# Filling the pad columns of the pitched token rows in DRAM, and the count on the store semaphore

A Trainium2 kernel in raw Bass, reviewed for correctness before it was run.

## The reference

~~~python
import math
import jax, jax.numpy as jnp
from jax import lax
import numpy as np
D_MODEL = 1024
BATCH = 1
SEQ = 512
DEPTH = 1
MEM_LEN = 256
HEAD_DIM = 64
EPS = 1e-6
A_HEADS = 6
A_PATTERNS = ((128, 1), (512, 4), (2048, 16))
N_BUCKETS = 32
REL_MAX_DIST = 2048
B_HEADS = 4
B_KEY_DIM = 64
B_VAL_DIM = 96
B_CHUNK = 64
C_HEADS = 4
N_EXPERTS = 64
TOP_K = 8
N_GROUPS = 8
TOPK_GROUPS = 4
EXPERT_HIDDEN = 256
SHARED_HIDDEN = 256
ROUTED_SCALE = 2.5
MOE_BLOCK = 128
A_WIDTH = A_HEADS * HEAD_DIM
B_QK_WIDTH = B_HEADS * B_KEY_DIM
B_WIDTH = B_HEADS * B_VAL_DIM
C_WIDTH = C_HEADS * HEAD_DIM
N_BRANCHES = 3
IN_SPLITS = (A_WIDTH, A_WIDTH, A_WIDTH, B_QK_WIDTH, B_QK_WIDTH, B_WIDTH, B_WIDTH, C_WIDTH, N_BRANCHES * D_MODEL)
IN_WIDTH = sum(IN_SPLITS)
kernel_name = 'hybrid_dilated_hgrn2_memxattn_moe_block'
def split_cols(t, sizes):
    out, start = [], 0
    for s in sizes:
        out.append(t[..., start:start + s])
        start += s
    return out
def rmsnorm(t, g):
    tf = t.astype(jnp.float32)
    tf = tf * lax.rsqrt(jnp.mean(tf * tf, axis=-1, keepdims=True) + EPS)
    return (tf * g.astype(jnp.float32)).astype(t.dtype)
def t5_bucket(dist):
    d = dist.astype(jnp.int32)
    max_exact = N_BUCKETS // 2
    large = max_exact + (jnp.log(jnp.maximum(d, 1).astype(jnp.float32) / max_exact)
                         / math.log(REL_MAX_DIST / max_exact) * (N_BUCKETS - max_exact)).astype(jnp.int32)
    return jnp.where(d < max_exact, d, jnp.minimum(large, N_BUCKETS - 1))
def dilated_window_attention(q, k, v, rel_bias, window, dilation):
    B, S, H, E = q.shape
    w = window // dilation
    L = S // dilation
    nb = -(-L // w)
    Lp = nb * w
    def to_residue(t):
        t = t.reshape(B, L, dilation, H, E).transpose(0, 2, 3, 1, 4)
        return jnp.pad(t, ((0, 0), (0, 0), (0, 0), (0, Lp - L), (0, 0)))
    qs, ks, vs = to_residue(q), to_residue(k), to_residue(v)
    qb = qs.reshape(B, dilation, H, nb, w, E)
    def with_prev(t):
        tp = jnp.pad(t, ((0, 0), (0, 0), (0, 0), (w, 0), (0, 0)))
        return jnp.concatenate([tp[:, :, :, :Lp].reshape(B, dilation, H, nb, w, E),
                                t.reshape(B, dilation, H, nb, w, E)], axis=4)
    kb, vb = with_prev(ks), with_prev(vs)
    i = jnp.arange(w)[:, None]
    c = jnp.arange(2 * w)[None, :]
    steps = w + i - c
    in_band = (steps >= 0) & (steps <= w)
    blk = jnp.arange(nb)[:, None, None]
    valid = in_band[None] & ((blk > 0) | (c[None] >= w))
    bias = rel_bias.astype(jnp.float32)[t5_bucket(jnp.clip(steps, 0, w) * dilation)]
    bias = bias.transpose(2, 0, 1)
    logits = jnp.einsum('brhnie,brhnce->brhnic', qb, kb) + bias[None, None, :, None]
    logits = jnp.where(valid[None, None, None], logits, -jnp.inf)
    m = jnp.max(logits, axis=-1, keepdims=True)
    p = jnp.exp(logits - m)
    den = jnp.sum(p, axis=-1, keepdims=True)
    o = jnp.einsum('brhnic,brhnce->brhnie', p, vb) / den
    lse = (m + jnp.log(den))[..., 0]
    o = o.reshape(B, dilation, H, Lp, E)[:, :, :, :L].transpose(0, 3, 1, 2, 4).reshape(B, S, H, E)
    lse = lse.reshape(B, dilation, H, Lp)[:, :, :, :L].transpose(0, 3, 1, 2).reshape(B, S, H)
    return o, lse
def dilated_attention_branch(qa, ka, va, q_norm, k_norm, rel_bias):
    B, S, _ = qa.shape
    q = rmsnorm(qa.reshape(B, S, A_HEADS, HEAD_DIM), q_norm).astype(jnp.float32) * HEAD_DIM ** -0.5
    k = rmsnorm(ka.reshape(B, S, A_HEADS, HEAD_DIM), k_norm).astype(jnp.float32)
    v = va.reshape(B, S, A_HEADS, HEAD_DIM).astype(jnp.float32)
    outs, lses = [], []
    for window, dilation in A_PATTERNS:
        o, lse = dilated_window_attention(q, k, v, rel_bias, window, dilation)
        outs.append(o)
        lses.append(lse)
    wts = jax.nn.softmax(jnp.stack(lses, axis=0), axis=0)
    o = jnp.sum(jnp.stack(outs, axis=0) * wts[..., None], axis=0)
    return o.reshape(B, S, A_WIDTH).astype(qa.dtype)
def chunked_gated_recurrence(q, k, log_f, v):
    B, S, H, DK = q.shape
    DV = v.shape[-1]
    nc = S // B_CHUNK
    def chunks(t):
        return t.reshape(B, nc, B_CHUNK, H, t.shape[-1]).transpose(1, 0, 3, 2, 4)
    causal = jnp.tril(jnp.ones((B_CHUNK, B_CHUNK), bool))[:, :, None]
    def step(state, inp):
        qt, kt, gt, vt = inp
        b = jnp.cumsum(gt, axis=2)
        diff = jnp.where(causal, b[:, :, :, None, :] - b[:, :, None, :, :], -jnp.inf)
        scores = jnp.einsum('bhtk,bhsk,bhtsk->bhts', qt, kt, jnp.exp(diff))
        o = (jnp.einsum('bhts,bhsv->bhtv', scores, vt)
             + jnp.einsum('bhtk,bhkv->bhtv', qt * jnp.exp(b), state))
        b_last = b[:, :, -1:, :]
        state = (jnp.exp(b_last[:, :, 0, :])[..., None] * state
                 + jnp.einsum('bhsk,bhsv->bhkv', kt * jnp.exp(b_last - b), vt))
        return state, o
    state0 = jnp.zeros((B, H, DK, DV), jnp.float32)
    _, o = lax.scan(step, state0, (chunks(q), chunks(k), chunks(log_f), chunks(v)))
    return o.transpose(1, 0, 3, 2, 4).reshape(B, S, H, DV)
def hgrn2_branch(qb, fb, ib, og, lower_bound, out_norm):
    B, S, _ = qb.shape
    q = jax.nn.silu(qb.astype(jnp.float32)).reshape(B, S, B_HEADS, B_KEY_DIM) * B_KEY_DIM ** -0.5
    f = lower_bound + (1.0 - lower_bound) * jax.nn.sigmoid(fb.astype(jnp.float32))
    f = f.reshape(B, S, B_HEADS, B_KEY_DIM)
    k = 1.0 - f
    v = ib.astype(jnp.float32).reshape(B, S, B_HEADS, B_VAL_DIM)
    o = chunked_gated_recurrence(q, k, jnp.log(f), v)
    o = rmsnorm(o, out_norm.reshape(B_HEADS, B_VAL_DIM))
    o = o * jax.nn.silu(og.astype(jnp.float32)).reshape(B, S, B_HEADS, B_VAL_DIM)
    return o.reshape(B, S, B_WIDTH).astype(qb.dtype)
def memory_branch(qc, mem_n, w_mem_kv, q_norm, k_norm):
    B, S, _ = qc.shape
    M = mem_n.shape[1]
    km, vm = split_cols(mem_n @ w_mem_kv, (C_WIDTH, C_WIDTH))
    k = rmsnorm(km.reshape(B, M, C_HEADS, HEAD_DIM), k_norm).astype(jnp.float32)
    v = vm.reshape(B, M, C_HEADS, HEAD_DIM).astype(jnp.float32)
    q = rmsnorm(qc.reshape(B, S, C_HEADS, HEAD_DIM), q_norm).astype(jnp.float32) * HEAD_DIM ** -0.5
    p = jax.nn.softmax(jnp.einsum('bshe,bmhe->bhsm', q, k), axis=-1)
    o = jnp.einsum('bhsm,bmhe->bshe', p, v)
    return o.reshape(B, S, C_WIDTH).astype(qc.dtype)
def swiglu(t, w_up, w_down):
    gate, up = split_cols(t @ w_up, (w_down.shape[0], w_down.shape[0]))
    return (jax.nn.silu(gate) * up) @ w_down
def routed_experts(u, idx, wts, w_exp_up, w_exp_down):
    T, D = u.shape
    TK = T * TOP_K
    flat_e = idx.reshape(-1).astype(jnp.int32)
    order = jnp.argsort(flat_e).astype(jnp.int32)
    e_sorted = flat_e[order]
    counts = jnp.bincount(flat_e, length=N_EXPERTS).astype(jnp.int32)
    padded = (counts + MOE_BLOCK - 1) // MOE_BLOCK * MOE_BLOCK
    start = jnp.cumsum(counts) - counts
    pend = jnp.cumsum(padded)
    pstart = pend - padded
    dest = pstart[e_sorted] + jnp.arange(TK, dtype=jnp.int32) - start[e_sorted]
    n_blocks = -(-TK // MOE_BLOCK) + N_EXPERTS
    slot_of_row = jnp.full((n_blocks * MOE_BLOCK,), TK, jnp.int32).at[dest].set(order)
    block_expert = jnp.minimum(jnp.searchsorted(pend, jnp.arange(n_blocks, dtype=jnp.int32) * MOE_BLOCK,
                                                side='right'), N_EXPERTS - 1)
    tok_of_slot = jnp.concatenate([jnp.arange(TK, dtype=jnp.int32) // TOP_K, jnp.full((1,), T, jnp.int32)])
    w_of_slot = jnp.concatenate([wts.reshape(-1).astype(jnp.float32), jnp.zeros((1,), jnp.float32)])
    u_pad = jnp.concatenate([u, jnp.zeros((1, D), u.dtype)], axis=0)
    def step(acc, blk):
        slots = lax.dynamic_slice_in_dim(slot_of_row, blk * MOE_BLOCK, MOE_BLOCK)
        tok = tok_of_slot[slots]
        e = block_expert[blk]
        y = swiglu(u_pad[tok], w_exp_up[e], w_exp_down[e])
        return acc.at[tok].add(y.astype(jnp.float32) * w_of_slot[slots][:, None]), None
    acc, _ = lax.scan(step, jnp.zeros((T + 1, D), jnp.float32), jnp.arange(n_blocks, dtype=jnp.int32))
    return acc[:T]
def moe_ffn(u, w_router, router_bias, w_exp_up, w_exp_down, w_shared_up, w_shared_down):
    T = u.shape[0]
    per_group = N_EXPERTS // N_GROUPS
    s = jax.nn.sigmoid(u.astype(jnp.float32) @ w_router.astype(jnp.float32))
    choice = s + router_bias.astype(jnp.float32)
    group_score = jnp.sum(lax.top_k(choice.reshape(T, N_GROUPS, per_group), 2)[0], axis=-1)
    _, top_groups = lax.top_k(group_score, TOPK_GROUPS)
    group_mask = jnp.sum(jax.nn.one_hot(top_groups, N_GROUPS, dtype=jnp.float32), axis=1) > 0
    expert_mask = jnp.repeat(group_mask, per_group, axis=1)
    _, idx = lax.top_k(jnp.where(expert_mask, choice, -jnp.inf), TOP_K)
    w = jnp.take_along_axis(s, idx, axis=1)
    w = ROUTED_SCALE * w / jnp.sum(w, axis=-1, keepdims=True)
    routed = routed_experts(u, idx, w, w_exp_up, w_exp_down)
    shared = swiglu(u, w_shared_up, w_shared_down).astype(jnp.float32)
    return (routed + shared).astype(u.dtype)
def setup_inputs(seed: int = 0) -> dict:
    key = jax.random.key(seed)
    ks = jax.random.split(key, 24)
    f32 = jnp.float32
    def nrm(k, shape, scale):
        return jax.random.normal(k, shape, f32) * scale
    def gain(k, shape):
        return 1.0 + 0.02 * jax.random.normal(k, shape, f32)
    L = DEPTH
    return {
        'x': nrm(ks[0], (BATCH, SEQ, D_MODEL), 1.0),
        'mem': nrm(ks[1], (BATCH, MEM_LEN, D_MODEL), 1.0),
        'attn_norm_g': gain(ks[2], (L, D_MODEL)),
        'w_in': nrm(ks[3], (L, D_MODEL, IN_WIDTH), D_MODEL ** -0.5),
        'q_norm_a': gain(ks[4], (L, HEAD_DIM)),
        'k_norm_a': gain(ks[5], (L, HEAD_DIM)),
        'rel_bias': nrm(ks[6], (N_BUCKETS, A_HEADS), 0.1),
        'lb_logits': nrm(ks[7], (DEPTH + 1, B_QK_WIDTH), 0.5),
        'out_norm_b': gain(ks[8], (L, B_WIDTH)),
        'mem_norm_g': gain(ks[9], (L, D_MODEL)),
        'w_mem_kv': nrm(ks[10], (L, D_MODEL, 2 * C_WIDTH), D_MODEL ** -0.5),
        'q_norm_c': gain(ks[11], (L, HEAD_DIM)),
        'k_norm_c': gain(ks[12], (L, HEAD_DIM)),
        'w_branch_a': nrm(ks[13], (L, A_WIDTH, D_MODEL), A_WIDTH ** -0.5),
        'w_branch_b': nrm(ks[14], (L, B_WIDTH, D_MODEL), B_WIDTH ** -0.5),
        'w_branch_c': nrm(ks[15], (L, C_WIDTH, D_MODEL), C_WIDTH ** -0.5),
        'w_out': nrm(ks[16], (L, D_MODEL, D_MODEL), D_MODEL ** -0.5),
        'ffn_norm_g': gain(ks[17], (L, D_MODEL)),
        'w_router': nrm(ks[18], (L, D_MODEL, N_EXPERTS), D_MODEL ** -0.5),
        'router_bias': nrm(ks[19], (L, N_EXPERTS), 0.01),
        'w_exp_up': nrm(ks[20], (L, N_EXPERTS, D_MODEL, 2 * EXPERT_HIDDEN), D_MODEL ** -0.5),
        'w_exp_down': nrm(ks[21], (L, N_EXPERTS, EXPERT_HIDDEN, D_MODEL), EXPERT_HIDDEN ** -0.5),
        'w_shared_up': nrm(ks[22], (L, D_MODEL, 2 * SHARED_HIDDEN), D_MODEL ** -0.5),
        'w_shared_down': nrm(ks[23], (L, SHARED_HIDDEN, D_MODEL), SHARED_HIDDEN ** -0.5),
    }
def reference(x, mem, attn_norm_g, w_in, q_norm_a, k_norm_a, rel_bias, lb_logits, out_norm_b,
              mem_norm_g, w_mem_kv, q_norm_c, k_norm_c, w_branch_a, w_branch_b, w_branch_c, w_out,
              ffn_norm_g, w_router, router_bias, w_exp_up, w_exp_down, w_shared_up, w_shared_down):
    B, S, D = x.shape
    lower_bounds = jnp.cumsum(jax.nn.softmax(lb_logits.astype(jnp.float32), axis=0), axis=0)
    for layer in range(DEPTH):
        h = rmsnorm(x, attn_norm_g[layer])
        qa, ka, va, qb, fb, ib, og, qc, gate_pre = split_cols(h @ w_in[layer], IN_SPLITS)
        ya = dilated_attention_branch(qa, ka, va, q_norm_a[layer], k_norm_a[layer], rel_bias)
        yb = hgrn2_branch(qb, fb, ib, og, lower_bounds[layer], out_norm_b[layer])
        yc = memory_branch(qc, rmsnorm(mem, mem_norm_g[layer]), w_mem_kv[layer], q_norm_c[layer], k_norm_c[layer])
        g_a, g_b, g_c = split_cols(jax.nn.sigmoid(gate_pre), (D, D, D))
        mixed = (g_a * (ya @ w_branch_a[layer]) + g_b * (yb @ w_branch_b[layer])
                 + g_c * (yc @ w_branch_c[layer]))
        x = x + mixed @ w_out[layer]
        u = rmsnorm(x, ffn_norm_g[layer]).reshape(B * S, D)
        y = moe_ffn(u, w_router[layer], router_bias[layer], w_exp_up[layer], w_exp_down[layer],
                    w_shared_up[layer], w_shared_down[layer])
        x = x + y.reshape(B, S, D)
    return x
_drawn_inputs = setup_inputs
def setup_inputs(seed=0):
    import zlib
    import numpy as np
    out = dict(_drawn_inputs(seed))
    spreads = {}
    factors = {'q_norm_a': 3.409, 'mem_norm_g': 2.954, 'q_norm_c': 3.559}
    for name, (base, spread) in spreads.items():
        noise = np.random.default_rng([zlib.crc32(name.encode()), seed]).standard_normal(out[name].shape)
        drawn = base * np.exp(spread * noise) if base else spread * noise
        out[name] = __import__('jax').numpy.asarray(drawn.astype(out[name].dtype))
    for name, factor in factors.items():
        out[name] = (out[name] * factor).astype(out[name].dtype)
    return out
~~~

## The kernel before

This version passed the check below.

Parts that the change does not touch are left out, as marked.

~~~python
from contextlib import ExitStack
import numpy as np
import concourse.bass as bass
from concourse import mybir
F32 = mybir.dt.float32
F32R = mybir.dt.float32r
I32 = mybir.dt.int32
U32 = mybir.dt.uint32
ALU = mybir.AluOpType
ACT = mybir.ActivationFunctionType
AX = mybir.AxisListType
P = 128
D, T, M = 1024, 512, 256
KD, NT, NM = D // P, T // P, M // P
HD = 64
AW, BK, BV, CW = 6 * HD, 4 * HD, 4 * 96, 4 * HD
VD = 96
EPS = 1e-6
LEVELS = 7
E, FH = 64, 256
GROUPS, TOP_GROUPS, TOP_K = 8, 4, 8
ROUTED_SCALE = 2.5
MASKED = -1e30
SPAN = T + P
QA, KA, VA, QB, IB, OG, QC, GATES = 0, 384, 768, 1152, 1664, 2048, 2432, 2688
A_PAIRS, C_PAIRS = 3, 2
UNITS = 2 * NT
EARLY = 3 * KD - (A_PAIRS + C_PAIRS) * UNITS // 2
ROWS = 96
DMA_ENGINES = 16
SHARE = ROWS // DMA_ENGINES
PASSES = -(-T // ROWS)
TURN = 4
BLOCKS = 3
SLOTS, HIGHS = 12, 6
LEAD = 5
NO_TOKEN = 4096.0
PITCH = 9
PER = P // DMA_ENGINES
SETS = E // PER
TO_INT = 12582912.0
# ... lines 42 to 73 left out
def build(nc, io, out, const, u_dram, table_dram, debug=None):
    ctx = ExitStack()
    with ctx:
        u_pitched = nc.dram_tensor("u_pitched", (T * PITCH, D // (PITCH - 1)), F32).ap()
        u_units, u_rows = u_pitched, u_pitched.rearrange("(t n) d -> t (n d)", n=PITCH)
        def sem(name):
            return ctx.enter_context(nc.semaphore(name))
        words = 53200
        arena_base = -(-nc.sbuf_base // 32) * 32
        arena = ctx.enter_context(nc.sbuf_tensor("arena", [P, words], F32))
# ... lines 84 to 141 left out
        ffn_gain = at(bias_at + 1024, D)
        u_tok = at(gates_at + 4096, NT, D)
        s_hid = at(qa_at, NT, FH)
        ro = [at(ib_at + n * 256, NT, E) for n in range(16)]
# ... lines 146 to 171 left out
        fold = rounded("fold", logits_at + 2048, SHARE, ROWS)
        deal_more = at(logits_at + 2048 + SHARE * ROWS, TURN * DMA_ENGINES + PER)
        dealt_to = view(deal_more[:, 0:TURN * DMA_ENGINES], TURN, DMA_ENGINES)
        own = deal_more[:, TURN * DMA_ENGINES:TURN * DMA_ENGINES + PER]
        lo_hot = rounded("lo_hot", gates_at + 4096, NT, E, DMA_ENGINES)
        half_words = 2 * SETS * SHARE * 3 * PER
        hi_hot = [rounded(f"hi_hot{h}", o, 2 * SETS, SHARE * 3, PER)
                  for h, o in enumerate((bias_at, staging_at + 2 * D - half_words))]
        own_part = rounded("own_part", ib_at, SHARE, 3, E)
        slot_at = [ring_at + 2048 * n for n in (2, 3, 4, 5, 0, 1)] + [gates_at + 2048 * n for n in (0, 1, 4, 5)] + [x_at, x_at + 2048]
        raw = [at(o, 4, 512) for o in slot_at]
        low_part = [rounded(f"low{n}", o, 4, 512) for n, o in enumerate(slot_at)]
        high_part = [rounded(f"high{n}", o, 4, 512) for n, o in
                     enumerate((ka_at, ka_at + 2048, hT_at, hT_at + 2048, gates_at + 4096, gates_at + 6144))]
        gathered = at(staging_at, 2, D)
        y_out = at(logits_at, 2, D)
        gatheredT = rounded("gatheredT", bias_at, 2, 2, KD, ROWS)
        hidT = rounded("hidT", logits_at + 2048 + 768, 2, 2, 2 * ROWS)
        hid = at(qa_at, 2, FH)
        e_tanh = at(qa_at + 512, 2, FH)
        e_act = at(qa_at + 1024, 2, FH)
        most = small[:, 308:309]
        most_i = small[:, 309:310].bitcast(I32)
        rel = small[:, 312:318]
        eps = small[:, 298:299]
        ps = [ctx.enter_context(nc.psum_tensor(f"bank{n}", [P, 512], F32)) for n in range(8)]
        c_in = [sem(f"const_in{n}") for n in range(12)]
        x_in = [sem(f"x_in{t}") for t in range(NT)]
        mem_in = sem("mem_in")
        front_in = [sem(f"front_in{s}") for s in range(2)]
        front_high, front_low, front_used = map(sem, ("front_high", "front_low", "front_used"))
        f_done, f_high, f_low, gains_done, gains_out = map(sem, ("f_done", "f_high", "f_low", "gains_done", "gains_out"))
        table_out, hankel_in = sem("table_out"), sem("hankel_in")
        x_squared, x_rooted, x_normed, mem_normed = map(sem, ("x_squared", "x_rooted", "x_normed", "mem_normed"))
        unit_done, unit_out = sem("unit_done"), sem("unit_out")
        v_step = sem("v_step")
        lb_in_exp, lb_exp = sem("lb_in_exp"), sem("lb_exp")
        f_exp, f_ready, q_tanh, log_ready = map(sem, ("f_exp", "f_ready", "q_tanh", "log_ready"))
        diff_ready, expo_ready, kq_ready = map(sem, ("diff_ready", "expo_ready", "kq_ready"))
        level_done, level_taken = sem("level_done"), sem("level_taken")
        inc_done, state_ready = sem("inc_done"), sem("state_ready")
        qk_summed, qk_rooted = sem("qk_summed"), sem("qk_rooted")
        o_summed, o_rooted, og_tanh, c_summed, c_rooted = map(sem, ("o_summed", "o_rooted", "og_tanh", "c_summed", "c_rooted"))
        staged, pair_done, pair_out = map(sem, ("staged", "pair_done", "pair_out"))
        qk_done, max_ready, exp_done, pT_done, pT_out, pv_done, y_done = map(
            sem, ("qk_done", "max_ready", "exp_done", "pT_done", "pT_out", "pv_done", "y_done"))
        gate_done, gate_tanh, gate_out = map(sem, ("gate_done", "gate_tanh", "gate_out"))
        x_again, s_down_in = sem("x_again"), sem("s_down_in")
        yT_done, yT_high, yT_low, mix_done, mix_taken, mixed, mixT_high, mixT_low = map(
            sem, ("yT_done", "yT_high", "yT_low", "mix_done", "mix_taken", "mixed", "mixT_high", "mixT_low"))
        x1_done, x1_ready, x1_squared, x1_rooted, u_ready = map(sem, ("x1_done", "x1_ready", "x1_squared", "x1_rooted", "u_ready"))
        u_stored, uT_done, uT_high, uT_low, router_high, router_low = map(
            sem, ("u_stored", "uT_done", "uT_high", "uT_low", "router_high", "router_low"))
        r_done, r_tanh, r_turned, picked_ready, place_done, routed = map(sem, ("r_done", "r_tanh", "r_turned", "picked_ready", "place_done", "routed"))
        s_up, s_tanhed, s_hidden, s_hidT_done, s_hidT_out, s_down, out_ready, out_stored = map(
            sem, ("s_up", "s_tanhed", "s_hidden", "s_hidT_done", "s_hidT_out", "s_down", "out_ready", "out_stored"))
        raw_in = [sem(f"raw_in{s}") for s in range(SLOTS)]
        high_done, low_done, block_used = sem("high_done"), sem("low_done"), sem("block_used")
        place_split, hot_ready, set_done, own_ready, folded, index_ready = map(
            sem, ("place_split", "hot_ready", "set_done", "own_ready", "folded", "index_ready"))
        gather_in = [sem(f"gather_in{n}") for n in range(2)]
        gT_done, gT_high, gT_low = map(sem, ("gT_done", "gT_high", "gT_low"))
        tanh_done, act_ready, hid_ready, hidT_done, hidT_high, hidT_low = map(
            sem, ("tanh_done", "act_ready", "hid_ready", "hidT_done", "hidT_high", "hidT_low"))
        y_ready, added = map(sem, ("y_ready", "added"))
        groups = [("qf", QB, 512), ("qa", QA, AW), ("ka", KA, AW), ("va", VA, AW), ("ib", IB, BV), ("og", OG, BV),
                  ("kv", None, 2 * CW), ("qc", QC, CW)]
        G0, B0, O0, S0 = 16, 28, 32, 36
        def block_shape(w):
            if w < G0:
                return 4, groups[w // 2][2]
            return (8, 256) if w < O0 else (4, 512)
        def raw_block(w):
            a, b = block_shape(w)
            return view(front_raw[w % 2][:, 0:a * b], a, b)
        def split_block(w):
            a, b = block_shape(w)
            both = s_up_split[w - S0] if w >= S0 else front_split[w % 2]
            return [view(both[:, part, 0:a * b], a, b) for part in range(2)]
        tiles_of = {"kv": NM}
        plan = [("table", 0), ("table", 1), ("group", 0)] + [("bias", h) for h in range(6)]
        for g in range(1, len(groups)):
            plan += [("group", g), ("level", g - 1)]
        plan += [("level", LEVELS), ("kdT", 0), ("kdT", 1), ("increments", 0)] + [("o", c) for c in range(NT)]
        units = []
        for kind, k in plan:
            if kind == "group":
                units += [(groups[k][0], t) for t in range(tiles_of.get(groups[k][0], NT))]
            elif kind not in ("level", "increments"):
                units.append((kind, k))
        number = {u: n for n, u in enumerate(units)}
        token_major = {"qa": (qa, AW), "ka": (ka, AW), "va": (va, AW), "ib": (ib, BV), "og": (og, BV), "qc": (qc, CW)}
        def group_done(g):
            return number[groups[g][0], tiles_of.get(groups[g][0], NT) - 1] + 1
        def one(e):
            return slice(e, e + 1) if isinstance(e, int) else bass.ds(e, 1)
        def set_bank(g):
            return ps[(4, 7, 5)[g // 3]], 144 * (g % 3)
        def up_bank(t):
            return ps[t or 6]
        def score_at(c, h):
            return (c // 2 * 2 + h % 2) * 4 + c % 2 * 2 + h // 2
        def used(w):
            if w < G0:
                return (unit_done, group_done(w // 2)) if w % 2 else (front_used, w // 2 + 1)
            if w < B0:
                return gate_done, 2 * (w - G0) + 2
            if w < O0:
                return mix_done, 3 * (2 * (w - B0) + 2)
            return (x1_done, NT * ((w - O0) // 2 + 1)) if w % 2 else (front_used, G0 // 2 + (w - O0) // 2 + 1)
        block = ctx.enter_context(nc.Block())
        @block.sync
        def _(sp):
            for t in range(NT):
                sp.dma_start(x_tok[:, t, :], io["x"][0, t * P:(t + 1) * P, :]).then_inc(x_in[t], 16)
            for name, r0 in (("attn_norm_g", 0), ("mem_norm_g", 8), ("lb_logits", 20)):
                src = io[name].rearrange("a (k p) -> (a k) p", p=P)
                sp.dma_start(gain_rows[r0:r0 + src.shape[0], :], src).then_inc(c_in[2], 16)
            sp.dma_start(square[:, :, :], const["square"]).then_inc(c_in[0], 16)
            w_in = io["w_in"][0].rearrange("(k p) n -> p k n", p=P)
            w_kv = io["w_mem_kv"][0].rearrange("(k p) n -> p k n", p=P)
            w_branch = io["w_branches"].rearrange("(k p) n -> p k n", p=P)
            w_out = io["w_out"][0].rearrange("(k p) n -> p k n", p=P)
            w_sup = io["w_shared_up"][0].rearrange("(p k) n -> p k n", p=P)
            w_sdn = io["w_shared_down"][0].rearrange("(k p) n -> p k n", p=P)
            def load_block(w):
                if w >= 2:
                    sp.wait_ge(front_low, w - 1)
                if w < G0:
                    _, column, width = groups[w // 2]
                    k0 = 4 * (w % 2)
                    src = w_kv[:, k0:k0 + 4, :] if column is None else w_in[:, k0:k0 + 4, column:column + width]
                elif w < B0:
                    src = w_in[:, :, GATES + 256 * (w - G0):GATES + 256 * (w - G0 + 1)]
                elif w < O0:
                    src = w_branch[:, :, 256 * (w - B0):256 * (w - B0 + 1)]
                elif w < S0:
                    half, k0 = (w - O0) // 2, 4 * (w % 2)
                    src = w_out[:, k0:k0 + 4, half * 512:(half + 1) * 512]
                else:
                    src = w_sup[:, 4 * (w - S0):4 * (w - S0) + 4, :]
                sp.dma_start(raw_block(w), src).then_inc(front_in[w % 2], 16)
            sp.wait_ge(x_in[NT - 1], 16)
            load_block(0)
            sp.dma_start(mem[:, :, :], io["mem"][0].rearrange("(t p) d -> p t d", p=P)).then_inc(mem_in, 16)
            load_block(1)
            sp.wait_ge(unit_out, number["table", 1] + 1)
            sp.dma_start(table_dram, table[0:6, :]).then_inc(table_out, 16)
            sp.wait_ge(table_out, 16)
            for h in range(6):
                src = bass.AP(table_dram.tensor, h * SPAN, [[1, P], [1, T]])
                sp.dma_start(hankel[:, h, :], src).then_inc(hankel_in, 16)
            for w in range(2, G0 + 2):
                load_block(w)
            sp.dma_start(w_router[:, :, :], io["w_router"][0].rearrange("(p k) n -> p k n", p=P)).then_inc(c_in[10], 16)
            with sp.Fori(0, (B0 - G0) // 2 - 1) as i:
                for q in range(2):
                    sp.wait_ge(front_low, i * 2 + (G0 + q + 1))
                    src = w_in[:, :, bass.ds(i * 512 + (GATES + 256 * (q + 2)), 256)]
                    sp.dma_start(raw_block(G0 + q), src).then_inc(front_in[q], 16)
            for w in range(B0, O0):
                load_block(w)
            sp.wait_ge(gate_done, 3 * KD)
            sp.wait_ge(max_ready, A_PAIRS * UNITS)
            sp.dma_start(ffn_gain, bcast(io["ffn_norm_g"], P, D)).then_inc(c_in[11], 16)
            sp.dma_start(x_tok[:, :, :], io["x"][0].rearrange("(t p) d -> p t d", p=P)).then_inc(x_again, 16)
            sp.wait_ge(yT_done, KD)
            sp.dma_start(router_bias, bcast(io["router_bias"], P, E)).then_inc(c_in[9], 16)
            sp.dma_start(rs[:, 616:616 + NT * SETS], const["tokens"]).then_inc(c_in[9], 16)
            sp.dma_start(deal_in, const["deal"]).then_inc(c_in[9], 16)
            for w in range(O0, S0 + 2):
                load_block(w)
            for t in range(NT):
                sp.wait_ge(u_ready, t + 1)
                sp.dma_start(u_rows[t * P:(t + 1) * P, 0:D], u_tok[:, t, :]).then_inc(u_stored, 16)
            sp.wait_ge(x1_done, 2 * NT)
            sp.dma_start(s_down_w[:, :, :], w_sdn).then_inc(s_down_in, 16)
            up_src = io["w_exp_up"][0].rearrange("e (p j k) n -> p e j (k n)", p=P, j=2)
            dn_src = io["w_exp_down"][0].rearrange("e (p k) n -> p e (k n)", p=P)
            def load_expert(e, n, u0):
                for j in range(BLOCKS):
                    load_expert_block(e, n, j, u0)
            def load_expert_block(e, n, j, u0):
                s = (BLOCKS * n + j) % SLOTS
                if not isinstance(e, int):
                    sp.wait_ge(block_used, u0 + (BLOCKS + 2 - SLOTS if j == 2 else j - SLOTS + (n == 0)))
                elif not isinstance(u0, int):
                    sp.wait_ge(block_used, u0 - BLOCKS * n)
                elif s < 4:
                    sp.wait_ge(x1_done, 2 * NT)
                elif s < 6:
                    sp.wait_ge(front_low, S0 + s - 3)
                elif s < 10:
                    sp.wait_ge(s_up, NT)
                else:
                    sp.wait_ge(out_stored, 16 * NT)
                if j < 2:
                    sp.dma_start(raw[s].rearrange("p k n -> p (k n)"), up_src[:, e, j, :]).then_inc(raw_in[s], 16)
                else:
                    sp.dma_start(raw[s].rearrange("p k n -> p (k n)"), dn_src[:, e, :]).then_inc(raw_in[s], 16)
            load_expert(0, 0, 0)
            load_expert(1, 1, 3)
            load_expert(2, 2, 6)
            load_expert_block(3, 3, 0, 9)
            for t in range(NT):
                sp.wait_ge(out_ready, t + 1)
                sp.dma_start(out[0, t * P:(t + 1) * P, :], x_tok[:, t, :]).then_inc(out_stored, 16)
            load_expert_block(3, 3, 1, 9)
            load_expert_block(3, 3, 2, 9)
            with sp.Fori(1, E // TURN) as g:
                for n in range(TURN):
                    load_expert(g * TURN + n, n, g * (BLOCKS * TURN) + BLOCKS * n)
            sp.wait_ge(routed, 1)
            fullest = sp.value_load(most_i[0:1, 0:1], min_val=0, max_val=T)
            with sp.If(fullest > ROWS):
                with sp.Fori(1, PASSES) as r:
                    with sp.If(fullest > r * ROWS):
                        for n in range(TURN):
                            load_expert(n, n, r * (BLOCKS * E) + BLOCKS * n)
                        with sp.Fori(1, E // TURN) as g:
                            for n in range(TURN):
                                load_expert(g * TURN + n, n, r * (BLOCKS * E) + (g * (BLOCKS * TURN) + BLOCKS * n))
        @block.gpsimd
        def _(pool):
            pool.memset(eps, EPS).then_inc(c_in[8], 1)
            pool.wait_ge(c_in[8], 1)
            pool.memset(rel[32:33, :], 1.0).then_inc(c_in[8], 1)
            for n, name in enumerate(("q_norm_a", "k_norm_a", "q_norm_c", "k_norm_c")):
                for half in range(2):
                    pool.dma_start(gain_rows[16 + n:17 + n, half * HD:(half + 1) * HD], io[name]).then_inc(c_in[1], 16)
            pool.dma_start(rel[0:32, :], io["rel_bias"]).then_inc(c_in[5], 16)
            pool.dma_start(bucket[0:33, :], const["bucket"]).then_inc(c_in[6], 16)
            pool.dma_start(out_norm, bcast(io["out_norm_b"], P, BV)).then_inc(c_in[7], 16)
            bound, unit_bound = pool.to_reg(T - 1), pool.to_reg(PITCH * (T - 1))
            out_rows = out.rearrange("a t d -> (a t) d")
            turn = pool.alloc_register("passes_done")
            target = pool.alloc_register("wait_value")
            def wait_pass(semaphore, r, scale, plus):
                if isinstance(r, int):
                    pool.wait_ge(semaphore, plus)
                else:
                    pool.reg_mul(target, turn, scale)
                    pool.reg_add(target, target, plus)
                    pool.wait_ge(index_ready, 1)
                    pool.wait_ge(semaphore, target)
            def gather(e, r):
                if e >= 2:
                    wait_pass(gT_done, r, E, e - 1)
                pool.indirect_dma_start(gathered[0:ROWS, e % 2, :], None, u_units,
                                        bass.IndirectOffsetOnAxis(ap=unit_index[0:ROWS, e:e + 1], axis=0),
                                        bounds_check=unit_bound, oob_is_err=False).then_inc(gather_in[e % 2], 16)
            def scatter(e, r):
                wait_pass(y_ready, r, E, e + 1)
                if not isinstance(r, int) or e >= 1:
                    wait_pass(added, r, 16 * E, 16 * e)
                pool.indirect_dma_start(out_rows, bass.IndirectOffsetOnAxis(ap=index[0:ROWS, e:e + 1], axis=0),
                                        y_out[0:ROWS, e % 2, :], None, bounds_check=bound, oob_is_err=False,
                                        compute_op=ALU.add).then_inc(added, 16)
            def expert_pass(r):
                wait_pass(index_ready, r, 1, 1)
                for e in range(4):
                    gather(e, r)
                for e in range(E):
                    if e + 4 < E:
                        gather(e + 4, r)
                    if isinstance(r, int) and e == 0:
                        pool.wait_ge(out_stored, 16 * NT)
                    scatter(e, r)
                wait_pass(added, r, 16 * E, 16 * E)
            pool.wait_ge(u_stored, 16 * NT)
            expert_pass(0)
            pool.reg_mov(turn, 0)
            fullest = pool.value_load(most_i[0:1, 0:1], min_val=0, max_val=T)
            with pool.If(fullest > ROWS):
                with pool.Fori(1, PASSES) as r:
                    with pool.If(fullest > r * ROWS):
                        pool.reg_add(turn, turn, 1)
                        expert_pass(r)
        @block.scalar
        def _(act):
            def copy(o, i, **kw):
                return nc.scalar.activation(o, i, ACT.Copy, **kw)
            def high_block(w):
                if w >= S0:
                    act.wait_ge(*((mixed, KD) if w == S0 else (x1_done, 2 * NT)))
                elif w >= 2:
                    act.wait_ge(*used(w - 2))
                act.wait_ge(front_in[w % 2], 16 * (w // 2 + 1))
                copy(split_block(w)[0], raw_block(w)).then_inc(front_high, 1)
            for t in range(NT):
                act.wait_ge(x_in[t], 16)
                nc.scalar.activation(xn[:, t, :], x_tok[:, t, :], ACT.Square,
                                     accum_out=small[:, t:t + 1]).then_inc(x_squared, 1)
            act.wait_ge(c_in[8], 2)
            act.wait_ge(x_squared, NT)
            nc.scalar.activation(small[:, 6:10], small[:, 0:4], ACT.Sqrt, bias=eps,
                                 scale=1.0 / D).then_inc(x_rooted, 1)
            act.wait_ge(gains_done, 1)
            copy(gains[:, 0:24], ps[3][:, 0:24]).then_inc(gains_out, 1)
            high_block(0)
            act.wait_ge(gains_out, 1)
            def feature_major(f):
                act.wait_ge(f_done, f + 1)
                dst, src = (hT[0][:, f, :], ps[4 + f % 4][:, :]) if f < KD else (memT[0][:, f - KD, :], ps[4 + f % 4][:, 0:M])
                copy(dst, src, scale=gains[:, f:f + 1]).then_inc(f_high, 1)
            for f in range(KD):
                feature_major(f)
            high_block(1)
            for k in range(2):
                act.wait_ge(unit_done, k + 1)
                copy(table[0:6, k * T:min(SPAN, (k + 1) * T)], ps[k][0:6, 0:min(T, SPAN - k * T)]).then_inc(unit_out, 1)
            act.wait_ge(lb_in_exp, 1)
            nc.scalar.activation(lb[:, 0:4], lb[:, 0:4], ACT.Exp).then_inc(lb_exp, 1)
            act.wait_ge(mem_in, 16)
            for t in range(NM):
                nc.scalar.activation(at(gates_at + t * D, D), mem[:, t, :], ACT.Square,
                                     accum_out=small[:, 4 + t:5 + t]).then_inc(x_squared, 1)
            act.wait_ge(x_squared, NT + NM)
            nc.scalar.activation(small[:, 10:12], small[:, 4:6], ACT.Sqrt, bias=eps,
                                 scale=1.0 / D).then_inc(x_rooted, 1)
            def exponents(j):
                if j <= LEVELS:
                    act.wait_ge(diff_ready, j + 1)
                e = expo[j % 2]
                if j < LEVELS:
                    m = 1 << (LEVELS - 1 - j)
                    v = e.rearrange("p b (n m) -> p (b n) m", m=2 * m)
                    nc.scalar.activation(v[:, :, 0:m], v[:, :, 0:m], ACT.Exp, scale=-1.0).then_inc(expo_ready, 1)
                    nc.scalar.activation(v[:, :, m:2 * m], v[:, :, m:2 * m], ACT.Exp).then_inc(expo_ready, 1)
                elif j == LEVELS:
                    nc.scalar.activation(e, e, ACT.Exp, scale=-1.0).then_inc(expo_ready, 2)
                else:
                    act.wait_ge(kq_ready, j - 1)
                    nc.scalar.activation(e, bT[:, :, :], ACT.Exp).then_inc(expo_ready, 2)
            def forget_gate():
                act.wait_ge(unit_out, number["qf", 3] + 1)
                nc.scalar.activation(expo[0][:, :, :], fT[:, :, :], ACT.Exp, scale=-1.0).then_inc(f_exp, 1)
                nc.scalar.activation(expo[1][:, :, :], qT[:, :, :], ACT.Tanh, scale=0.5).then_inc(q_tanh, 1)
            def log_forget():
                act.wait_ge(f_ready, 1)
                nc.scalar.activation(fT[:, :, :], fT[:, :, :], ACT.Ln).then_inc(log_ready, 1)
            def roots_a():
                act.wait_ge(qk_summed, 2)
                nc.scalar.activation(small[:, 68:116], small[:, 20:68], ACT.Sqrt, bias=eps,
                                     scale=1.0 / HD).then_inc(qk_rooted, 1)
            def take_unit(kind, k):
                n = number[kind, k]
                bank = ps[n % 4]
                act.wait_ge(unit_done, n + 1)
                if kind == "qf":
                    ins = copy((qT, fT)[k // 2][:, k % 2, :], bank[:, :])
                elif kind == "bias":
                    ins = copy(bias[:, k, :], bank[:, :])
                elif kind == "kv":
                    ins = copy(kv[:, k, :], bank[:, :])
                elif kind == "kdT":
                    ins = copy(kdT[:, k, :], bank[:, 0:3 * P])
                elif kind == "o":
                    ins = copy(o_tok[:, k, :], bank[:, 0:BV])
                else:
                    dst, width = token_major[kind]
                    ins = copy(dst[:, k, :], bank[:, 0:width])
                ins.then_inc(unit_out, 1)
            for g, (kind, _, _) in enumerate(groups):
                high_block(2 * g + 2)
                if kind == "ib":
                    act.wait_ge(qk_summed, 2)
                for t in range(tiles_of.get(kind, NT)):
                    take_unit(kind, t)
                if g == 0:
                    for f in range(KD, 2 * KD):
                        feature_major(f)
                if g < len(groups) - 1:
                    high_block(2 * g + 3)
                if g == 0:
                    forget_gate()
                    for h in range(6):
                        take_unit("bias", h)
                    log_forget()
                    exponents(0)
                    exponents(1)
                else:
                    if kind == "va":
                        roots_a()
                    exponents(g + 1)
                if kind == "kv":
                    nc.scalar.activation(o_gate[:, :, :], og[:, :, :], ACT.Tanh, scale=0.5).then_inc(og_tanh, 1)
            for k in range(2):
                take_unit("kdT", k)
            high_block(2 * len(groups) + 1)
            act.wait_ge(c_summed, 2)
            nc.scalar.activation(small[:, 236:260], small[:, 212:236], ACT.Sqrt, bias=eps,
                                 scale=1.0 / HD).then_inc(c_rooted, 1)
            for k in range(NT):
                take_unit("o", k)
            act.wait_ge(o_summed, NT)
            nc.scalar.activation(small[:, 180:196], small[:, 164:180], ACT.Sqrt, bias=eps,
                                 scale=1.0 / VD).then_inc(o_rooted, 1)
            def gate(h, done):
                act.wait_ge(gate_done, done)
                nc.scalar.activation(ps[6 + h % 2][:, :], ps[6 + h % 2][:, :], ACT.Tanh, scale=0.5).then_inc(gate_tanh, 1)
            for h in range(EARLY):
                gate(h, h + 1)
                if h % 2:
                    high_block(G0 + h // 2 + 2)
            gate(EARLY, EARLY + 1)
            def attention(i, dilated, last_pair=False):
                pairs = 0 if dilated else A_PAIRS
                n0 = i * UNITS + pairs * UNITS
                act.wait_ge(pair_done, i + (pairs + 1))
                copy(qkT[:, 0, :], ps[0][:, :], scale=gains[:, (16 if dilated else 18):(17 if dilated else 19)]).then_inc(pair_out, 1)
                width = T if dilated else M
                copy(qkT[:, 1, 0:width], ps[1][:, 0:width], scale=gains[:, (17 if dilated else 19):(18 if dilated else 20)]).then_inc(pair_out, 1)
                def exponential(j):
                    keys = (j % NT + 1) * P if dilated else M
                    act.wait_ge(max_ready, n0 + (j + 1))
                    src = logits[:, j % 2, 0:keys] if dilated else ps[2 + j % 2][:, 0:keys]
                    nc.scalar.activation(probs[:, j % 2, 0:keys], src, ACT.Exp, bias=small[:, 284 + j % 2:285 + j % 2],
                                         accum_out=small[:, 288 + j % 2:289 + j % 2]).then_inc(exp_done, 1)
                def gate_of(k):
                    gate(k, i * 4 + (pairs * 4 + EARLY + k + 1))
                def high_gates(q):
                    act.wait_ge(front_in[q], i * 16 + 16 * (pairs + (G0 + EARLY // 2 + 2) // 2 + 1))
                    copy(split_block(G0 + q)[0], raw_block(G0 + q)).then_inc(front_high, 1)
                exponential(0)
                for j in range(UNITS):
                    keys = (j % NT + 1) * P if dilated else M
                    if j == 0:
                        exponential(1)
                    act.wait_ge(pT_done, n0 + (j + 1))
                    copy(probsT[:, j % 2, 0:keys], ps[4][:, 0:keys]).then_inc(pT_out, 1)
                    if 0 < j < UNITS - 1:
                        exponential(j + 1)
                    if j == 1:
                        gate_of(1)
                    elif j == 2:
                        high_gates(0)
                    elif j == 4:
                        gate_of(2)
                    elif j == 6:
                        gate_of(3)
                        if not last_pair:
                            high_gates(1)
                if last_pair:
                    high_gates(1)
# ... lines 617 to 634 left out
            def root_tokens(t):
                act.wait_ge(x1_ready, NT + t + 1)
                nc.scalar.activation(u_tok[:, t, :], x_tok[:, t, :], ACT.Square,
                                     accum_out=small[:, t:t + 1]).then_inc(x1_squared, 1)
                act.wait_ge(x1_squared, t + 1)
# ... lines 640 to 732 left out
        def _(dve):
# ... lines 734 to 1004 left out
            def second_norm(t):
                dve.wait_ge(x1_rooted, t + 1)
                then(v.reciprocal(small[:, 12 + t:13 + t], small[:, 6 + t:7 + t]))
                v.scalar_tensor_tensor(u_tok[:, t, :].rearrange("p (k f) -> p f k", k=KD), x_tok[:, t, :].rearrange("p (f k) -> p f k", k=KD),
                                       small[:, 12 + t:13 + t], ffn_gain.rearrange("p (f k) -> p f k", k=KD), ALU.mult,
                                       ALU.mult).then_inc(u_ready, 1)
# ... lines 1011 to 1144 left out
            def read_deal(r):
# ... lines 1146 to 1148 left out
                v.tensor_reduce(slot_w[0:ROWS, :], ps[7][0:ROWS, E:3 * E].rearrange("p (v e) -> p e v", v=2), AX.X, ALU.add)
                v.tensor_scalar(unit_index[0:ROWS, :], ps[7][0:ROWS, 0:E], float(PITCH), PITCH * NO_TOKEN, ALU.mult, ALU.add)
                v.tensor_scalar(index[0:ROWS, :], ps[7][0:ROWS, 0:E], NO_TOKEN, None, ALU.add).then_inc(index_ready, 1)
            def low(q, u):
# ... lines 1153 to 1185 left out
            def expert_pass(m0, u0, r=0):
                if isinstance(r, int):
                    split_place(0, -1.0)
                    gate_parts()
                    dve.wait_ge(u_stored, 16 * NT)
                    dve.wait_ge(uT_done, NT)
                    for t in range(NT):
# ... lines 1193 to 1232 left out
        def _(pe):
# ... lines 1234 to 1449 left out
            def turn_tokens(t):
# ... lines 1451 to 1453 left out
                for k in range(KD):
                    last = tr(ps[2 * (t % 2) + k // 4][:, (k % 4) * P:(k % 4 + 1) * P], u_tok[:, t, k * P:(k + 1) * P], ident)
                last.then_inc(uT_done, 1)
            for kh in range(2):
# ... lines 1458 to 1630 left out
_INS = ['x', 'mem', 'attn_norm_g', 'w_in', 'q_norm_a', 'k_norm_a', 'rel_bias', 'lb_logits', 'out_norm_b',
        'mem_norm_g', 'w_mem_kv', 'q_norm_c', 'k_norm_c', 'w_branches', 'w_out',
        'ffn_norm_g', 'w_router', 'router_bias', 'w_exp_up', 'w_exp_down', 'w_shared_up', 'w_shared_down']
def kernel(**inputs):
# ... lines 1635 to 1639 left out
    for name in _INS:
        a = np.ascontiguousarray(inputs[name])
        arrays[f"in_{name}_dram"] = a
        io[name] = nc.dram_tensor(f"in_{name}_dram", a.shape, mybir.dt.from_np(a.dtype), kind="ExternalInput").ap()
    for name, a in shape_constants().items():
        arrays[f"const_{name}_dram"] = a
        const[name] = nc.dram_tensor(f"const_{name}_dram", a.shape, mybir.dt.from_np(a.dtype), kind="ExternalInput").ap()
    out = nc.dram_tensor("out_0_dram", (1, T, D), F32, kind="ExternalOutput").ap()
    u_dram = nc.dram_tensor("u_rows", (T, D), F32).ap()
    table_dram = nc.dram_tensor("distance_table", (6, SPAN), F32).ap()
# ... lines 1650 to 1653 left out
~~~

## The change

The normalized tokens go to DRAM in rows of nine 128-word units, of which eight hold data and the ninth is padding. The change also writes that ninth unit, by a second store per token tile that copies the tile's first 128 columns, so that every word of `u_pitched` is defined before the expert gathers index it. Both stores count on `u_stored`, and the gather queue now waits for the doubled total.

~~~diff
--- before.py
+++ after.py
@@ -343,8 +343,9 @@
                 load_block(w)
             for t in range(NT):
                 sp.wait_ge(u_ready, t + 1)
                 sp.dma_start(u_rows[t * P:(t + 1) * P, 0:D], u_tok[:, t, :]).then_inc(u_stored, 16)
+                sp.dma_start(u_rows[t * P:(t + 1) * P, D:], u_tok[:, t, 0:D // (PITCH - 1)]).then_inc(u_stored, 16)
             sp.wait_ge(x1_done, 2 * NT)
             sp.dma_start(s_down_w[:, :, :], w_sdn).then_inc(s_down_in, 16)
             up_src = io["w_exp_up"][0].rearrange("e (p j k) n -> p e j (k n)", p=P, j=2)
             dn_src = io["w_exp_down"][0].rearrange("e (p k) n -> p e (k n)", p=P)
@@ -437,9 +438,9 @@
                     if isinstance(r, int) and e == 0:
                         pool.wait_ge(out_stored, 16 * NT)
                     scatter(e, r)
                 wait_pass(added, r, 16 * E, 16 * E)
-            pool.wait_ge(u_stored, 16 * NT)
+            pool.wait_ge(u_stored, 2 * 16 * NT)
             expert_pass(0)
             pool.reg_mov(turn, 0)
             fullest = pool.value_load(most_i[0:1, 0:1], min_val=0, max_val=T)
             with pool.If(fullest > ROWS):
~~~

## The check

The check is the build for the chip, then a run in the instruction-level simulator with its race detector on. The run must end, and the outputs must be finite and agree with the reference within bounds. The ways it can end:

A. it passes
B. a data race: two accesses to the same memory (SBUF, PSUM or DRAM) that nothing orders, a PSUM bank conflict among them
C. a semaphore race: a wait that different increments can meet, or an increment or clear that is not ordered with a wait and can change what the wait sees
D. deadlock or hang: instructions wait on each other for ever, whether the build finds the cycle, the simulator stops, or the run times out
E. NaN or inf turns up in an output or on the way
F. wrong values: finite, but they differ from the reference by more than the check allows
G. a read of memory that was never written or still holds another tile's data, or an access out of bounds
H. the build refuses the kernel: no space, an operand or instruction that the hardware rules do not allow, or a check of the builder such as low-precision accumulation
I. the chip stops the program with an error

## The review, before the run

**Shapes and bounds.** `u_pitched` is (512·9, 128), so `u_rows` is (512, 1152). `u_rows[..., D:]` is 128 rows by 128 columns, and `u_tok[:, t, 0:D // (PITCH - 1)]` is [128, 128]. Both sides are F32 and each run is 512 bytes. The pad columns do not overlap columns 0:1024, so the two stores of a tile write disjoint DRAM. Safe.

**Source data.** `sp.wait_ge(u_ready, t + 1)` stands before both stores. `second_norm(t)` writes all of `u_tok[:, t, :]` in one instruction, which increments `u_ready`. No uninitialised read.

**Gather.** The unit index is 9·token and a row takes 1024 words, so the pad is not part of a gathered row. Values do not depend on the pad contents.

**Count on `u_stored`.** It used to receive 4 × 16 = 64. It now receives 8 × 16 = 128. `pool.wait_ge(u_stored, 2 * 16 * NT)` asks for 128, the full total, so every gather follows every store. Safe, and no wait exceeds what arrives, so nothing hangs.

**The other waiter on `u_stored`.** The Vector engine's `expert_pass` still has `dve.wait_ge(u_stored, 16 * NT)`, which is 64. Before the change that was the total, and it meant that all four stores had finished. Now it is half of the total.

Many sets of increments can bring the count to 64. It may be both stores of tiles 0 and 1, or partial counts from all eight stores. The DMA engines finish independently and each posts its own +1. The Trainium skill's DMA page ("DMA: Bandwidth & Descriptors") says that completion is not FIFO per issuing engine and that an intermediate value does not tell which bytes have landed. SP places no wait on `u_stored` between stores; only `u_ready` separates the tiles. All eight can be in flight together.

**What that wait protects.** `u_tok = at(gates_at + 4096, NT, D)` is 4·1024 = 4096 words. `lo_hot = rounded("lo_hot", gates_at + 4096, NT, E, DMA_ENGINES)` is 4·64·16 = 4096 words at the same offset, so `lo_hot[:, t]` lies exactly on `u_tok[:, t, :]`. The loop `for t in range(NT):` after the two waits is presumably where `lo_hot` is written; its body is left out.

`dve.wait_ge(uT_done, NT)` covers the Tensor engine's reads of `u_tok`. Only the `u_stored` wait covers the reads by the DMA stores. With 64 met by tiles 0 and 1, the stores of tiles 2 and 3 may still be reading while the Vector engine overwrites their source.

**Does timing hide it?** The Vector engine arrives after `split_place` and `gate_parts`, so the stores have probably finished and the numbers would come out right. That is not an order. No other visible chain from the stores of tiles 2 and 3 reaches the Vector engine: the gather queue's wait at 128 is on Pool, and gathers themselves need `index_ready`, which the Vector engine posts later.

**How the rest of the kernel treats this.** `x_in` has one semaphore per tile, `gather_in` and `front_in` alternate and reissue only after consumption, and `raw_in` is per slot. `out_stored` is waited on at 16·NT, its full total. `added` is waited on at 16·e, before the next scatter issues. Among the visible waits, this is the only one on a partial count of several DMAs in flight.

**Other buffers and banks.** PSUM is untouched. `sp.wait_ge(x1_done, 2 * NT)` and the later expert loads are unchanged, and the added stores only delay SP's queue slightly. `high_part` also reaches `gates_at + 4096`, but that reuse presumably comes after `lo_hot` is consumed and its code is not shown.

**Least trusted place:** `dve.wait_ge(u_stored, 16 * NT)`. A detector should object at the wait, since different increments can meet it. If it treats one queue's DMAs as finishing in order, it would instead report the overwrite of `u_tok` for tiles 2 and 3 as a data race.

Chances: A 9%, B 24%, C 62%, D 1%, E 1%, F 1%, G 1%, H 1%, I 0%.

Forecast: C.

## The result

The version failed with a semaphore race.

~~~text
SemaphoreRace: DVE (I-4365) waits for semaphore $184 u_stored >= 64, which can be met by SP (I-206) (incremented it to 16), SP (I-207) (incremented it to 32), SP (I-209) (incremented it to 48), SP (I-210) (incremented it to 64) and also by SP (I-212) (incremented it to 80), SP (I-213) (incremented it to 96), SP (I-215) (incremented it to 112), SP (I-216) (incremented it to 128): on hardware the wait may pass after either.
~~~

## The repair

A later version passed the same check. Against the failing version:

~~~diff
--- before.py
+++ after.py
@@ -227,19 +227,19 @@
             sem, ("s_up", "s_tanhed", "s_hidden", "s_hidT_done", "s_hidT_out", "s_down", "out_ready", "out_stored"))
         raw_in = [sem(f"raw_in{s}") for s in range(SLOTS)]
         high_done, low_done, block_used = sem("high_done"), sem("low_done"), sem("block_used")
         place_split, hot_ready, set_done, own_ready, folded, index_ready = map(
             sem, ("place_split", "hot_ready", "set_done", "own_ready", "folded", "index_ready"))
         gather_in = [sem(f"gather_in{n}") for n in range(2)]
         gT_done, gT_high, gT_low = map(sem, ("gT_done", "gT_high", "gT_low"))
         tanh_done, act_ready, hid_ready, hidT_done, hidT_high, hidT_low = map(
             sem, ("tanh_done", "act_ready", "hid_ready", "hidT_done", "hidT_high", "hidT_low"))
-        y_ready, added = map(sem, ("y_ready", "added"))
+        y_ready, added, gaps_filled = map(sem, ("y_ready", "added", "gaps_filled"))
         groups = [("qf", QB, 512), ("qa", QA, AW), ("ka", KA, AW), ("va", VA, AW), ("ib", IB, BV), ("og", OG, BV),
                   ("kv", None, 2 * CW), ("qc", QC, CW)]
         G0, B0, O0, S0 = 16, 28, 32, 36
         def block_shape(w):
             if w < G0:
                 return 4, groups[w // 2][2]
             return (8, 256) if w < O0 else (4, 512)
         def raw_block(w):
             a, b = block_shape(w)
@@ -328,29 +328,29 @@
                 for q in range(2):
                     sp.wait_ge(front_low, i * 2 + (G0 + q + 1))
                     src = w_in[:, :, bass.ds(i * 512 + (GATES + 256 * (q + 2)), 256)]
                     sp.dma_start(raw_block(G0 + q), src).then_inc(front_in[q], 16)
             for w in range(B0, O0):
                 load_block(w)
             sp.wait_ge(gate_done, 3 * KD)
             sp.wait_ge(max_ready, A_PAIRS * UNITS)
             sp.dma_start(ffn_gain, bcast(io["ffn_norm_g"], P, D)).then_inc(c_in[11], 16)
+            sp.dma_start(u_rows[:, D:], io["x"][0, :, D - D // (PITCH - 1):]).then_inc(gaps_filled, 16)
             sp.dma_start(x_tok[:, :, :], io["x"][0].rearrange("(t p) d -> p t d", p=P)).then_inc(x_again, 16)
             sp.wait_ge(yT_done, KD)
             sp.dma_start(router_bias, bcast(io["router_bias"], P, E)).then_inc(c_in[9], 16)
             sp.dma_start(rs[:, 616:616 + NT * SETS], const["tokens"]).then_inc(c_in[9], 16)
             sp.dma_start(deal_in, const["deal"]).then_inc(c_in[9], 16)
             for w in range(O0, S0 + 2):
                 load_block(w)
             for t in range(NT):
                 sp.wait_ge(u_ready, t + 1)
                 sp.dma_start(u_rows[t * P:(t + 1) * P, 0:D], u_tok[:, t, :]).then_inc(u_stored, 16)
-                sp.dma_start(u_rows[t * P:(t + 1) * P, D:], u_tok[:, t, 0:D // (PITCH - 1)]).then_inc(u_stored, 16)
             sp.wait_ge(x1_done, 2 * NT)
             sp.dma_start(s_down_w[:, :, :], w_sdn).then_inc(s_down_in, 16)
             up_src = io["w_exp_up"][0].rearrange("e (p j k) n -> p e j (k n)", p=P, j=2)
             dn_src = io["w_exp_down"][0].rearrange("e (p k) n -> p e (k n)", p=P)
             def load_expert(e, n, u0):
                 for j in range(BLOCKS):
                     load_expert_block(e, n, j, u0)
             def load_expert_block(e, n, j, u0):
                 s = (BLOCKS * n + j) % SLOTS
@@ -433,19 +433,20 @@
                 for e in range(4):
                     gather(e, r)
                 for e in range(E):
                     if e + 4 < E:
                         gather(e + 4, r)
                     if isinstance(r, int) and e == 0:
                         pool.wait_ge(out_stored, 16 * NT)
                     scatter(e, r)
                 wait_pass(added, r, 16 * E, 16 * E)
-            pool.wait_ge(u_stored, 2 * 16 * NT)
+            pool.wait_ge(gaps_filled, 16)
+            pool.wait_ge(u_stored, 16 * NT)
             expert_pass(0)
             pool.reg_mov(turn, 0)
             fullest = pool.value_load(most_i[0:1, 0:1], min_val=0, max_val=T)
             with pool.If(fullest > ROWS):
                 with pool.Fori(1, PASSES) as r:
                     with pool.If(fullest > r * ROWS):
                         pool.reg_add(turn, turn, 1)
                         expert_pass(r)
         @block.scalar
~~~

## Which parts matter

Each of these was run through the same check:

- only the part of the repair at lines 236 to 236 (from `y_ready, added = map(sem, ("y_ready", "added"))`) of the failing version: failed with a semaphore race, as before
- only the part of the repair at lines 347 to 347 (from `sp.dma_start(u_rows[t * P:(t + 1) * P, D:], u_tok[:, t, 0:D // (PITCH `) of the failing version: deadlocked ("DeadlockException: Deadlock detected! / simulate(): machine quiescent with 35 timeline(s) still parked — deadlock: /   core 0 I-2345: parked on SemWait { wait: SyncWait { sync_type: semaphore, id: 227, ant_name: Some("gT_done"), wait_mode: sem_ge_imm, wait_value: Some(1), wait_reg: None }, receive_overhead_ns: 8 }")
- the repair without its part at lines 337 to 337 (from `sp.dma_start(x_tok[:, :, :], io["x"][0].rearrange("(t p) d -> p t d", `) of the failing version: deadlocked ("DeadlockException: Deadlock detected! / simulate(): machine quiescent with 35 timeline(s) still parked — deadlock: /   core 0 I-2346: parked on SemWait { wait: SyncWait { sync_type: semaphore, id: 227, ant_name: Some("gT_done"), wait_mode: sem_ge_imm, wait_value: Some(1), wait_reg: None }, receive_overhead_ns: 8 }")
- the repair without its part at lines 347 to 347 (from `sp.dma_start(u_rows[t * P:(t + 1) * P, D:], u_tok[:, t, 0:D // (PITCH `) of the failing version: failed with a semaphore race ("SemaphoreRace: SP (I-213) increments semaphore 184:u_stored from 64 to 80 and is not ordered after Pool (I-566)'s wait for it >= 64, which can be met by SP (I-207) (incremented it to 16), SP (I-208) (incremented it to 32), SP (I-210) (incremented it to 48), SP (I-211) (incremented it to 64) and also by SP (I-208) (incremented it to 32), SP (I-210) (incremented it to 48), SP (I-211) (incremented it to 64) and this update: on hardware the wait may pass after either.")
- the repair without its part at lines 442 to 442 (from `pool.wait_ge(u_stored, 2 * 16 * NT)`) of the failing version: deadlocked ("DeadlockException: Deadlock detected! / simulate(): machine quiescent with 35 timeline(s) still parked — deadlock: /   core 0 I-2346: parked on SemWait { wait: SyncWait { sync_type: semaphore, id: 227, ant_name: Some("gT_done"), wait_mode: sem_ge_imm, wait_value: Some(1), wait_reg: None }, receive_overhead_ns: 8 }")

## Why

**The fault.** The change puts a second DMA per token tile on a semaphore that two engines wait on, and it updates only one of those waits.

Before the change, `u_stored` received 4 × 16 = 64 increments. Both `pool.wait_ge(u_stored, 16 * NT)` and `dve.wait_ge(u_stored, 16 * NT)` asked for 64, which meant that every store had finished.

The added line `sp.dma_start(u_rows[t * P:(t + 1) * P, D:], u_tok[:, t, 0:D // (PITCH - 1)]).then_inc(u_stored, 16)` raises the total to 8 × 16 = 128. The Pool wait was raised to `2 * 16 * NT`. The Vector engine's wait, in its own `expert_pass`, stayed at 64, which is now half of the total.

**The message.** SP issues the eight stores with no wait on `u_stored` between them; only `u_ready` separates the tiles. The tool lists eight SP instructions that carry the count from 0 to 128 in steps of 16. The first four bring it to 64 in issue order. The other four are not held back until the Vector engine has passed its wait, so a different set can also bring the count to 64. That is "on hardware the wait may pass after either". The tool does not name Pool's wait for 128, which no proper subset of the stores can meet.

**What the repair does.** It takes the pad write off `u_stored`. One DMA fills the pad columns of all 512 rows from `io["x"]`, and it counts on a new semaphore, `gaps_filled`. `u_stored` is incremented by four stores again, 64 in all, so the unchanged Vector wait for 64 again means all of them.

This is a cure, not a silencing. The new fill does not read `u_tok`, so the Vector engine needs no order against it before it reuses that memory. Pool waits for both semaphores before it gathers.

**Which parts matter.**

- Adding only the `gaps_filled` declaration leaves the race as it was. The declaration only supplies a name.
- Removing only the second store ends in deadlock. Pool's `pool.wait_ge(u_stored, 2 * 16 * NT)` stands before `expert_pass(0)`, and now only 64 can arrive, so Pool issues no gather. The parked wait for `gT_done` at 1 presumably lies downstream of the first gather.
- The repair that keeps Pool's wait at 128 deadlocks the same way.
- The repair without the fill also deadlocks, since Pool's `pool.wait_ge(gaps_filled, 16)` then comes before the gathers and nothing increments it.
- The repair that keeps the second store still races. Pool's wait is back at 64 against eight increments, and the tool now reports it against Pool, at the increment from 64 to 80.

So removing the second store from `u_stored` cures the Vector wait. Lowering Pool's wait must go with it. The wait on `gaps_filled` needs the fill that increments it.

**A smaller repair.** Changing the Vector wait to `dve.wait_ge(u_stored, 2 * 16 * NT)` would make both waits ask for the full total and would also cover the second store's read of `u_tok`. Not run.

**Not settled.** No run shows that the pad needs to be written: the version before passed without it. No run shows whether the detector would also have reported the overwrite of `u_tok` as a data race. The engine of the parked `gT_done` wait is not printed, and the code that increments `gT_done` is left out.

## On a chip

It could do harm. The Trainium skill's page "DMA: Bandwidth & Descriptors" says that DMAs in flight on one semaphore can fill a count before an earlier one has landed, and by the code's offsets `lo_hot` lies on `u_tok`, so an early pass could let the Vector engine overwrite a tile that a store is still reading, and wrong rows could then be gathered. The `lo_hot` write itself is left out, and no run shows how often timing would expose this.

## The review in hindsight

The review named the fault and the letter. The deciding step was to look for every waiter on the semaphore whose total had changed: "Now it is half of the total", said of the Vector engine's wait after Pool's had been found correct at 128.

It then checked that SP places no wait on `u_stored` between the stores, which is what makes different sets of increments able to reach 64. The tool's list of eight SP increments matches this count.

It also separated the question of timing from that of order, noting that the stores have probably finished by then but "That is not an order". The data race it kept as second choice rests on the same missing order; the run stopped at the semaphore race and does not show whether that would follow. No real flaw decides anything here.

## What to carry to other kernels

When a change adds an increment to a semaphore, list every wait on it on every engine and compare each value with the new total; raising one waiter does not raise the others. A wait for part of the total of several DMAs in flight does not say which have landed, even if they were issued in order from one queue. If only one waiter depends on the added DMA, and no other waiter reuses memory that the DMA reads or writes, a semaphore of its own leaves the other counts as they were; but a wait without its increment never passes, and an increment without its wait orders nothing.
